# A change to a kernel

A Trainium2 kernel in Tile. Each change is traced through the code before it is run; then its result is given, and at the end why.

## The inputs

From the reference program:

~~~python
D_MODEL = 1024
BATCH = 1
SEQ = 512
DEPTH = 2
DEC_BATCH = 1
DEC_SEQ = 32
PAST_LEN = 256
CHUNK = 64
Q_BLOCK = 128
MIX_WIDTH = D_MODEL
FOX_HEADS = 8
FOX_HEAD_DIM = MIX_WIDTH // 2 // FOX_HEADS
FOX_WIDTH = FOX_HEADS * FOX_HEAD_DIM
MLA_HEADS = 4
MLA_NOPE_DIM = 128
MLA_ROPE_DIM = 64
MLA_V_DIM = MIX_WIDTH // 2 // MLA_HEADS
MLA_WIDTH = MLA_HEADS * MLA_V_DIM
MLA_Q_RANK = 256
MLA_KV_RANK = 128
ROPE_THETA = 10000.0
N_MEM = 256
X_HEADS = 4
X_HEAD_DIM = D_MODEL // X_HEADS
D_FF = 4 * D_MODEL
EPS = 1e-6
FORGET_BIAS = 2.0
IN_SPLITS = [FOX_WIDTH, 2 * FOX_WIDTH, 3 * FOX_WIDTH, 3 * FOX_WIDTH + FOX_HEADS,
             3 * FOX_WIDTH + FOX_HEADS + MLA_Q_RANK,
             3 * FOX_WIDTH + FOX_HEADS + MLA_Q_RANK + MLA_KV_RANK]
IN_COLS = 3 * FOX_WIDTH + FOX_HEADS + MLA_Q_RANK + MLA_KV_RANK + MLA_ROPE_DIM
kernel_name = "hybrid_fox_mla_streaming_encoder_step"
~~~

The reference program's inputs, by name, type and shape:

~~~text
x_prompt: float32 [1, 512, 1024]
x_sample: float32 [1, 32, 1024]
mem_prompt: float32 [1, 256, 1024]
cache_fox_k: float32 [2, 1, 256, 8, 64]
cache_fox_v: float32 [2, 1, 256, 8, 64]
cache_fox_logf: float32 [2, 1, 256, 8]
cache_mla_ckv: float32 [2, 1, 256, 128]
cache_mla_krope: float32 [2, 1, 256, 64]
cache_mem_k: float32 [2, 1, 256, 4, 256]
cache_mem_v: float32 [2, 1, 256, 4, 256]
norm_mix: float32 [2, 1024]
w_in: float32 [2, 1024, 1992]
b_forget: float32 [2, 8]
mla_q_norm: float32 [2, 256]
w_uq: float32 [2, 256, 768]
mla_kv_norm: float32 [2, 128]
w_ukv: float32 [2, 128, 1024]
w_out: float32 [2, 1024, 1024]
norm_cross: float32 [2, 1024]
norm_mem: float32 [2, 1024]
w_xq: float32 [2, 1024, 1024]
w_mk: float32 [2, 1024, 1024]
w_mv: float32 [2, 1024, 1024]
w_xo: float32 [2, 1024, 1024]
norm_mlp: float32 [2, 1024]
w_up: float32 [2, 1024, 4096]
w_down: float32 [2, 4096, 1024]
norm_final: float32 [1024]
~~~

## The kernel

This version passes the check below. Parts that the changes do not touch are left out, as marked.

~~~python
from contextlib import ExitStack
import numpy as np
import concourse.bass as bass
import concourse.tile as tile
from concourse import mybir
F32 = mybir.dt.float32
F32R = mybir.dt.float32r
BF16 = mybir.dt.bfloat16
AF = mybir.ActivationFunctionType
ALU = mybir.AluOpType
AX = mybir.AxisListType
L = 2
# ... lines 13 to 15 left out
NT = NP + NS
PAST = 256
HALF = NT // 2
# ... lines 19 to 24 left out
G_MIX, G_CROSS, G_MEM, G_MLP, G_FIN = 0, 16, 32, 48, 64
# ... lines 26 to 28 left out
GATE = slice(64, 96)
def halves(ap):
    return ap.rearrange("p (a b) -> p a b", a=2)
class Program:
    def __init__(self, ctx, tc, io):
        self.ctx, self.tc, self.nc, self.io = ctx, tc, tc.nc, io
        self.order = []
        self.raw = {}
# ... lines 37 to 39 left out
    def setup(self):
# ... lines 41 to 45 left out
        self.tp = ctx.enter_context(tc.tile_pool(name="tp", bufs=5))
        self.rp = ctx.enter_context(tc.tile_pool(name="rp", bufs=2))
# ... lines 48 to 69 left out
    def open_mixers(self, l):
# ... lines 71 to 77 left out
        self.mla_ctx, p = self.pool(f"mla{l}", "right")
# ... lines 79 to 111 left out
    def late_loads(self):
# ... lines 113 to 117 left out
        self.mask_f = self.t_tile("maskf")
        nc.sync.dma_start(out=self.mask_f[:, :288], in_=io["masks"])
    def late_constants(self):
# ... lines 121 to 123 left out
    def load_weights(self, upto):
        while self.n_loaded <= min(upto, len(self.order) - 1):
# ... lines 126 to 128 left out
            t = self.wraw.tile([128, 1024], F32, tag="raw", name="raw")
            self.nc.sync.dma_start(out=t[:, :n], in_=ap)
            self.raw[i] = t
            self.n_loaded += 1
    def split_piece(self, i, j):
        nc = self.nc
        self.load_weights(i)
        _, pieces, spare = self.order[i]
        out = self.split.setdefault(i, [None] * len(pieces))
        if out[j] is not None:
            return
        off, n = sum(pieces[:j]), pieces[j]
        if spare:
# ... lines 142 to 145 left out
        r = self.raw[i][:, off:off + n]
        nc.scalar.copy(h[:, :n], r)
# ... lines 148 to 150 left out
        if None not in out:
            self.raw.pop(i)
            self.n_split += 1
            self.load_weights(self.n_split + 1)
    def split_weights(self, upto, part=None):
        upto = min(upto, len(self.order) - 1)
        while self.n_split <= upto:
            i = self.n_split
            for j in range(len(self.order[i][1])):
                if part is not None and i == upto and j >= part:
                    return
                self.split_piece(i, j)
    def add_weights(self, ap, pieces, spare=False):
        self.order.append((ap, pieces, spare))
        return len(self.order) - 1
    def mm3(self, outs, wh, wl, ah, al, cols, start, stop):
        nc = self.nc
        trio = ((wl, ah), (wh, ah), (wh, al))
        for n, (w, a) in enumerate(trio):
            for o, (c0, c1) in zip(outs, cols):
                nc.tensor.matmul(o, w, a[:, c0:c1], start=start and n == 0, stop=stop and n == 2)
    def dense(self, ap, m, ah, al, evac, ntok=NT, kt=KT, ahead=1, spare=False, turns=False):
        per = 512 // m if m == 128 else kt // 2
        idx = self.add_weights(ap, [per * m] * (kt // per), spare)
        cols = [(0, HALF), (HALF, NT)] if ntok == NT else [(0, ntok)]
        st = {}
        def step(k, part=range(2)):
            if k == 0 and part[0] == 0:
                if ahead:
                    self.split_weights(idx)
                st["w"] = self.split[idx]
                if spare:
                    st["ps"] = [self.ps_t.tile([128, 512], F32, tag="pt", name="pds") for _ in range(2)]
                else:
                    st["ps"] = self.ps_d.tile([128, 2, 512], F32, tag="d", name="pd")
            if ahead and k in (1, 4):
# ... lines 187 to 189 left out
            outs = [(st["ps"][j][:m] if spare else st["ps"][:m, j])[:, :c1 - c0] for j, (c0, c1) in enumerate(cols)
                    if j in part]
            self.mm3(outs, h[:, o:o + m], lo[:, o:o + m], ah(k), al(k), [c for j, c in enumerate(cols) if j in part],
# ... lines 193 to 195 left out
        if turns:
            steps = []
            for j in range(2):
                steps += [(0.35, lambda k=k, j=j: step(k, [j])) for k in range(kt)]
                steps += [(0, lambda j=j: evac(j, st["ps"]))]
            return steps
        cost = 0.7 if ntok == NT else 0.33
        return [(cost, lambda k=k: step(k)) for k in range(kt)] + [(0, lambda: evac(st["ps"]))]
    def rsqrt(self, out, acc, scale, eps_col, eps, cols=((0, HALF), (HALF, NT))):
        nc = self.nc
        parts = []
        for c0, c1 in cols:
            ps = self.ps_s.tile([128, 512], F32, tag="s", name="pn")
            nc.tensor.matmul(ps[:, :c1 - c0], self.ones, acc[:, c0:c1], start=True, stop=True)
            parts.append((ps[:, :c1 - c0], slice(c0, c1)))
        n = cols[-1][1]
        l = self.t_tile("lt")
        for ps, c in parts:
            nc.scalar.activation(l[:, c], ps, AF.Ln, bias=self.eps[:, eps_col:eps_col + 1], scale=scale)
        nc.scalar.activation(out[:, :n], l[:, :n], AF.Exp, scale=-0.5)
        for ps, c in parts:
            nc.vector.scalar_tensor_tensor(l[:, c], ps, eps / scale, out[:, c], ALU.add, ALU.mult)
        nc.vector.scalar_tensor_tensor(l[:, :n], l[:, :n], -0.5 * scale, out[:, :n], ALU.mult, ALU.mult)
        nc.vector.scalar_tensor_tensor(out[:, :n], l[:, :n], 1.5, out[:, :n], ALU.add, ALU.mult)
    def split_x(self, k, goff):
# ... lines 221 to 223 left out
        nc.scalar.activation(self.Ah[:, k], x, AF.Copy, scale=g)
        nc.vector.scalar_tensor_tensor(self.Al[:, k], x, g, self.Ah[:, k].bitcast(F32), ALU.mult, ALU.subtract)
    def prep(self, k, goff):
        self.split_x(k, goff)
        self.square(k)
    def square(self, k):
# ... lines 230 to 234 left out
        else:
            sq = self.tp.tile([128, NT], F32, tag="t", name="sq")
            nc.scalar.activation(sq, x, AF.Square)
            nc.gpsimd.tensor_tensor(self.acc, self.acc, sq, ALU.add)
    def norm(self):
        self.R = self.rp.tile([128, NT], F32, tag="r", name="R")
        self.rsqrt(self.R, self.acc, 1.0 / D, 0, EPS)
    def softmax(self, ps, rows, n, P):
        nc = self.nc
        nm = self.sm.tile([128, 1], F32, tag="nm", name="nm")
        nc.vector.tensor_reduce(nm[:rows], ps[:rows, :n], AX.X, ALU.max, negate=True)
        ss = self.sm.tile([128, 1], F32, tag="ss", name="ss")
        nc.scalar.activation(P[:rows, :n], ps[:rows, :n], AF.Exp, bias=nm[:rows], accum_out=ss[:rows])
        return P, rows, n, ss
    def scale(self, P, rows, n, ss):
        nc = self.nc
        ri = self.sm.tile([128, 1], F32, tag="ri", name="ri")
        nc.vector.reciprocal(ri[:rows], ss[:rows])
        nc.vector.tensor_scalar(P[:rows, :n], P[:rows, :n], ri[:rows], None, ALU.mult)
# ... lines 254 to 256 left out
    def put_mixed(self, kt, cols, ps, rows=slice(0, 128)):
        nc = self.nc
        nc.scalar.copy(self.Bh[rows, kt, cols], ps)
        nc.vector.tensor_tensor(self.Bl[rows, kt, cols], ps, self.Bh[rows, kt, cols].bitcast(F32), ALU.subtract)
    def transposed(self, P, i, PT):
# ... lines 262 to 266 left out
        nc.scalar.copy(PT[:, 0:n, i * 128:(i + 1) * 128], pt[:, 0:n])
# ... lines 268 to 272 left out
    def sample_transposed(self, P, rows):
# ... lines 274 to 276 left out
        nc.tensor.transpose(pt[:32, 0, :rows], P[:rows, 0:32], self.ident[:rows, :rows])
        for j in range(2):
            nc.tensor.transpose(pt[:, 1 + j, :rows], P[:rows, 32 + j * 128:160 + j * 128], self.ident[:rows, :rows])
        v = PTs[:, :3 * rows].rearrange("p (b r) -> p b r", b=3)
        nc.scalar.copy(v[:32, 0], pt[:32, 0, :rows])
        nc.vector.tensor_copy(v[:, 1:3], pt[:, 1:3, :rows])
        return v
    def fox(self, l, pair, F):
        nc = self.nc
        st = {}
        units = []
        for hh in range(2):
            for i in range(4):
                def first(hh=hh, i=i):
# ... lines 291 to 293 left out
                    for m, (q, k, r) in enumerate(((self.Q1, self.K1, 96), (self.Q2, self.K2, 128))):
# ... lines 295 to 297 left out
                def mid(hh=hh, i=i):
                    st[hh, i] = self.scale(*st[hh, i])
# ... lines 300 to 303 left out
                units.append([first, mid, second, []])
        def last():
            pv = self.ps_t.tile([128, 512], F32, tag="pt", name="pv")
            blocks = [list(self.pv_blocks(st["PT", hh])) for hh in range(2)]
# ... lines 308 to 311 left out
            self.put_mixed(pair, slice(0, 512), pv)
# ... lines 313 to 321 left out
        def smid():
            st["s"] = self.scale(*st["s"])
        def ssecond():
            st["sT"] = self.sample_transposed(st.pop("s"), 64)
        def slast():
# ... lines 327 to 332 left out
            self.put_mixed(pair, slice(NP, NT), o)
        units.append([sfirst, smid, ssecond, [slast]])
        return units
    def mla(self, l, pair, F):
        nc = self.nc
        st = {}
        units = []
        for hh in range(2):
            for i in range(4):
                def first(hh=hh, i=i):
# ... lines 343 to 345 left out
                    for m, (q, r) in enumerate(((self.Qr1, 128), (self.Qr2, 64))):
# ... lines 347 to 350 left out
                def mid(hh=hh, i=i):
                    st[hh, i] = self.scale(*st[hh, i])
# ... lines 353 to 356 left out
                def last(hh=hh):
# ... lines 358 to 360 left out
                    self.put_mixed(4 + 2 * pair + hh, slice(0, 512), pv)
                units.append([first, mid, second, [last] if i == 3 else []])
        def sfirst():
            ps = self.ps_s.tile([128, 512], F32, tag="s", name="Ss")
            for hh in range(2):
                r = slice(64 * hh, 64 * hh + 64)
# ... lines 367 to 370 left out
        def smid():
            st["s"] = self.scale(*st["s"])
        def ssecond():
            st["sT"] = self.sample_transposed(st.pop("s"), 64)
        def slast():
# ... lines 376 to 380 left out
                                     start=b == 0, stop=b == 2)
            kt = 4 + 2 * pair
            ob = o[:, 0:2, :32]
            nc.scalar.copy(self.Bh[:, kt:kt + 2, NP:NT], ob)
            nc.vector.tensor_tensor(self.Bl[:, kt:kt + 2, NP:NT], ob, self.Bh[:, kt:kt + 2, NP:NT].bitcast(F32), ALU.subtract)
        units.append([sfirst, smid, ssecond, [slast]])
        return units
    def cross(self, l, h, F):
        nc = self.nc
        st = {}
        units = []
        for i in range(4):
            def first(i=i):
                ps = self.ps_s.tile([128, 512], F32, tag="s", name="S")
                for k in range(2):
                    qh, ql = [x[:, i * 128:(i + 1) * 128] for x in F["q", h, k]]
                    kh, kl = self.KMh[:, 2 * h + k], self.KMl[:, 2 * h + k]
                    for m, (a, b) in enumerate(((ql, kh), (qh, kh), (qh, kl))):
                        nc.tensor.matmul(ps[:, :256], a, b, start=k == 0 and m == 0, stop=k == 1 and m == 2)
                st[i] = self.softmax(ps, 128, 256, self.p_tile())
            def mid(i=i):
                st[i] = self.scale(*st[i])
            def second(i=i):
                if i == 0:
                    st["PT"] = [self.cross_pool.tile([128, 2, 512], F32R, tag=n, name=n, bufs=2) for n in ("PTh", "PTl")]
                P = st.pop(i)
                pt = self.ps_t.tile([128, 4, 128], F32, tag="pt", name="pt")
                for j in range(2):
                    nc.tensor.transpose(pt[:, j], P[:, j * 128:(j + 1) * 128], self.ident)
                ph, pl = [x[:, :, i * 128:(i + 1) * 128] for x in st["PT"]]
                nc.scalar.copy(ph, pt[:, 0:2])
                nc.vector.tensor_tensor(pl, pt[:, 0:2], ph.bitcast(F32), ALU.subtract)
            units.append([first, mid, second, []])
        def last(m):
            pv = self.ps_t.tile([128, 512], F32, tag="pt", name="pv")
            for j in range(2):
                c = slice(h * 256 + m * 128, h * 256 + (m + 1) * 128)
                vh, vl = self.VMh[:, j, c], self.VMl[:, j, c]
                ph, pl = [x[:, j] for x in st["PT"]]
                for n, (a, b) in enumerate(((vl, ph), (vh, ph), (vh, pl))):
                    nc.tensor.matmul(pv, a, b, start=j == 0 and n == 0, stop=j == 1 and n == 2)
            self.put_mixed(2 * h + m, slice(0, 512), pv)
        units[-1][3] = [lambda: last(0), lambda: last(1)]
        if h % 2 == 1:
            def sfirst():
                ps = self.ps_s.tile([128, 512], F32, tag="s", name="Ss")
                for hh in range(2):
                    for k in range(2):
                        nc.tensor.matmul(ps[32 * hh:32 * hh + 32, :256], F["qs", h - 1 + hh, k],
                                         F["ck", h - 1 + hh][:, k * 256:(k + 1) * 256], start=k == 0, stop=k == 1)
                st["s"] = self.softmax(ps, 64, 256, self.p_tile())
            def smid():
                st["s"] = self.scale(*st["s"])
            def ssecond():
                P = st.pop("s")
                pt = self.ps_t.tile([128, 4, 128], F32, tag="pt", name="pts")
                PTs = self.pp.tile([128, 192], F32, tag="pts", name="PTs", bufs=1)
                for j in range(2):
                    nc.tensor.transpose(pt[:, j, :64], P[:64, j * 128:(j + 1) * 128], self.ident[:64, :64])
                v = PTs[:, :128].rearrange("p (b r) -> p b r", b=2)
                nc.scalar.copy(v, pt[:, 0:2, :64])
                st["sT"] = v
            def slast():
                o = self.ps_t.tile([128, 4, 128], F32, tag="pt", name="os")
                for hh in range(2):
                    for m in range(2):
                        for j in range(2):
                            c = j * 256 + m * 128
                            nc.tensor.matmul(o[:, 2 * hh + m, :32], F["cv", h - 1 + hh][:, c:c + 128],
                                             st["sT"][:, j, 32 * hh:32 * hh + 32], start=j == 0, stop=j == 1)
                kt = 2 * (h - 1)
                ob = o[:, :, :32]
                nc.scalar.copy(self.Bh[:, kt:kt + 4, NP:NT], ob)
                nc.vector.tensor_tensor(self.Bl[:, kt:kt + 4, NP:NT], ob,
                                        self.Bh[:, kt:kt + 4, NP:NT].bitcast(F32), ALU.subtract)
            units.insert(4 if h == 1 else 0, [sfirst, smid, ssecond, [slast]])
# ... lines 457 to 467 stand in the diff
    def rope(self, t, rows, out):
        nc = self.nc
        n = rows // 32
        sw = self.tp.tile([128, NT], F32, tag="t", name="sw")
        for b in range(n):
            s = b ^ 1
# ... lines 474 to 489 stand in the diff
        nc.sync.dma_start(out=LF[f, NT:NK], in_=io["c_logf"][l])
        a, e = self.CC[:, 0:NT], self.qn[0]
        nc.vector.tensor_scalar(a[f], st["kr"][f], self.g[f, G_BF + l:G_BF + l + 1], None, ALU.add)
        nc.vector.scalar_tensor_tensor(e[f], a[f], -1.0, a[f], ALU.mult, ALU.min)
        nc.scalar.activation(e[f], e[f], AF.Exp)
        nc.scalar.activation(e[f], e[f], AF.Ln, bias=1.0)
    def gate_sums(self, l, st):
        nc, io = self.nc, self.io
        LF, C, f = self.Kn[0], self.Kn[1], GATE
        nc.vector.scalar_tensor_tensor(LF[f, 0:NT], self.CC[f, 0:NT], 0.0, self.qn[0][f], ALU.min, ALU.subtract)
        nc.sync.dma_start(out=io["o_lf"][l], in_=LF[64:72, 0:NT])
        nc.vector.tensor_tensor_scan(C[f, 0:NP], LF[f, 0:NP], LF[f, 0:NP], 0.0, ALU.add, ALU.bypass)
        nc.vector.tensor_tensor_scan(C[f, NT:NK], LF[f, NT:NK], LF[f, NT:NK], 0.0, ALU.add, ALU.bypass)
        nc.vector.tensor_tensor_scan(C[f, NP:NT], LF[f, NP:NT], LF[f, NP:NT], C[f, NK - 1:NK], ALU.add, ALU.bypass)
        for c, h in ((slice(0, NP), self.Qr1[0]), (slice(NP, NK), self.Qr1[1])):
            h = h[f, :c.stop - c.start]
            nc.scalar.copy(h, C[f, c])
            nc.vector.tensor_scalar(self.CC[f, c], h.bitcast(F32), self.c[f, C_SIGN:C_SIGN + 1], None, ALU.mult)
            nc.vector.scalar_tensor_tensor(self.CC[f, c], C[f, c], self.c[f, C_LO:C_LO + 1], self.CC[f, c],
                                           ALU.mult, ALU.add)
    def rotary_key(self, l, st):
        self.rope(st["kr"], 64, st["kr"][0:64])
        for r in range(2):
            self.nc.sync.dma_start(out=self.KRs[64 * r:64 * r + 64, NS:], in_=self.io["c_kr"][l])
    def split_kr(self, l, st):
        nc, kr = self.nc, st.pop("kr")
        nc.sync.dma_start(out=self.io["o_kr"][l], in_=kr[0:64])
        nc.sync.dma_start(out=self.KRs[0:64, 0:NS], in_=kr[0:64, NP:NT])
        nc.sync.dma_start(out=self.KRs[64:128, 0:NS], in_=kr[0:64, NP:NT])
        nc.scalar.copy(self.KR1[0:64], kr[0:64, 0:NP])
        nc.vector.tensor_tensor(self.KR1[64:128], kr[0:64, 0:NP], self.KR1[0:64].bitcast(F32), ALU.subtract)
    def gate_rows(self, pair, keys):
        f = GATE
        a, b = (C_KA, C_KC) if keys else (C_QA, C_QC)
        for hh in range(2):
            parts = ((self.K1, 0, NP), (self.Ks, NP, NK)) if keys else ((self.Q1, 0, NP), (self.Qs, NP, NT))
            h = 2 * pair + hh
            for out, c0, c1 in parts:
                self.nc.gpsimd.tensor_scalar(out[hh][f], self.CC[f, c0:c1], self.c[f, a:a + 1],
                                             self.c[f, b + h:b + h + 1], ALU.mult, ALU.add)
    def evac_fox_k(self, l, pair, ps):
        nc, io = self.nc, self.io
        t = self.t_tile("kt")
        self.scaled(t, ps, self.R, slice(0, 128))
        nc.sync.dma_start(out=io["o_fk"][l, 2 * pair:2 * pair + 2].rearrange("h d t -> (h d) t"), in_=t)
        for hh in range(2):
            h, r = 2 * pair + hh, slice(64 * hh, 64 * hh + 64)
            K1, K2, Ks = self.K1[hh], self.K2[hh], self.Ks[hh]
            nc.sync.dma_start(out=Ks[0:64, NS:], in_=io["c_fk"][l, h])
            nc.scalar.copy(K1[0:64], t[r, 0:NP])
            nc.vector.tensor_copy(K2[64:128], t[r, 0:NP])
            nc.vector.tensor_tensor(K2[0:64], t[r, 0:NP], (K2[64:128] if hh else K1[0:64]).bitcast(F32), ALU.subtract)
            nc.scalar.copy(Ks[0:64, 0:NS], t[r, NP:NT])
    def evac_fox_q(self, l, pair, ps):
        nc = self.nc
        for hh in range(2):
            h = 2 * pair + hh
            Q1, Q2, Qs = self.Q1[hh], self.Q2[hh], self.Qs[hh]
            t = self.t_tile("qt")
            self.scaled(t[0:64], ps, self.R, slice(64 * hh, 64 * hh + 64), 0.125)
            nc.scalar.copy(Q1[0:64], t[0:64, 0:NP])
            nc.scalar.copy(Q2[0:64], t[0:64, 0:NP])
            nc.vector.tensor_tensor(Q2[64:128], t[0:64, 0:NP], Q1[0:64].bitcast(F32), ALU.subtract)
            nc.scalar.copy(Qs[0:64], t[0:64, NP:NT])
    def evac_fox_v(self, l, pair, F, ps):
        nc, io = self.nc, self.io
        t = self.t_tile("vt")
        self.scaled(t, ps, self.R, slice(0, 128))
        nc.sync.dma_start(out=io["o_fv"][l, pair], in_=t)
        V = self.fox_pool.tile([128, 7, 128], F32, tag="v", name="V", bufs=2)
        nc.sync.dma_start(out=V[:, 5:7], in_=io["c_fv"][l, pair])
        F["v"], F["vt"] = V, t
    def turn_fox_v(self, F):
        nc = self.nc
        V, t = F["v"], F.pop("vt")
        pt = self.ps_t.tile([128, 4, 128], F32, tag="pt", name="ptv")
        for j in range(4):
            nc.tensor.transpose(pt[:, j], t[:, j * 128:(j + 1) * 128], self.ident)
        nc.scalar.copy(V[:, 0:4], pt)
        pt2 = self.ps_t.tile([128, 512], F32, tag="pt", name="ptv2")
        nc.tensor.transpose(pt2[:32, :128], t[:, NP:NT], self.ident)
        nc.vector.tensor_copy(V[:32, 4], pt2[:32, :128])
    def evac_cq(self, l, j, st, ps):
        nc = self.nc
# ... lines 574 to 581 stand in the diff
        if j == 0:
            st["sq"] = self.t_tile("cqs")
            nc.scalar.activation(st["sq"], t, AF.Square)
        else:
            nc.scalar.activation(t, t, AF.Square)
            nc.gpsimd.tensor_tensor(st["sq"], st["sq"], t, ALU.add)
    def norm_cq(self, st):
        st["Rq"] = self.rp.tile([128, NT], F32, tag="r", name="Rq")
        self.rsqrt(st["Rq"], st["sq"], 0.75, 1, 192.0 * EPS)
    def evac_ckv(self, st, ps):
        t = st["ckv"] = self.t_tile("ckv")
        self.scaled(t, ps, self.R, slice(0, 128))
        self.nc.scalar.activation(self.qn[1], t, AF.Square)
    def norm_ckv(self, st):
        st["Rk"] = self.t_tile("Rk")
        self.rsqrt(st["Rk"], self.qn[1], 1.0 / 128, 0, EPS)
    def split_ckv(self, l, st):
        nc, t, past = self.nc, st.pop("ckv"), st.pop("past")
        nc.vector.scalar_tensor_tensor(t, t, self.g[:, G_KV + l:G_KV + l + 1], st.pop("Rk"), ALU.mult, ALU.mult)
        nc.sync.dma_start(out=self.io["o_ckv"][l], in_=t)
        for blk, c, x in ((2, slice(0, NP), t[:, 0:NP]), (3, slice(0, NS), t[:, NP:NT]),
                          (3, slice(NS, NK - NP), past[:, :PAST])):
            nc.scalar.copy(self.Bh[:, blk, c], x)
            nc.vector.tensor_tensor(self.Bl[:, blk, c], x, self.Bh[:, blk, c].bitcast(F32), ALU.subtract)
    def uq_job(self, l, pair, F, st):
        idx = self.add_weights(self.io["w_uq"][l, pair], [384, 384])
        def step(m):
            self.split_weights(idx + m // 2, None if m == 0 else 1)
            ps = self.ps_d.tile([128, 2, 512], F32, tag="d", name="pd")
            cols = [(0, HALF), (HALF, NT)]
            outs = [ps[:, j, :HALF] for j in range(2)]
            for k in range(2):
                h, lo = self.split[idx][k]
                c = slice(m * 128, (m + 1) * 128)
                self.mm3(outs, h[:, c], lo[:, c], self.Bh[:, 6 + k], self.Bl[:, 6 + k], cols, k == 0, k == 1)
            if m:
                self.scaled(self.qn[m - 1], ps, st["Rq"], slice(0, 128))
            else:
                t = F["qr"] = self.t_tile("qr")
                self.scaled(t, ps, st["Rq"], slice(0, 128))
                self.rope(t, 128, t)
            if m == 2:
                self.split.pop(idx)
        return [(1.4, lambda m=m: step(m)) for m in range(3)]
    def split_qr(self, F):
        nc, t = self.nc, F.pop("qr")
        for hh in range(2):
            r = slice(64 * hh, 64 * hh + 64)
            Q1, Q2 = self.Qr1[hh], self.Qr2[hh]
            nc.scalar.copy(Q1[0:64], t[r, 0:NP])
            nc.vector.tensor_copy(Q1[64:128], t[r, 0:NP])
            nc.vector.tensor_tensor(Q2[0:64], t[r, 0:NP], Q1[r].bitcast(F32), ALU.subtract)
        nc.scalar.copy(self.qrs, t[:, NP:NT])
    def ukv_job(self, l, pair, F, st):
        idx = self.add_weights(self.io["w_ukv"][l, pair], [512])
        nc = self.nc
        toks = [(2, 0, 128), (2, 128, 256), (2, 256, 384), (2, 384, 512), (3, 0, NS), (3, NS, NS + 128), (3, NS + 128, NK - NP)]
        def kstep(hh):
            self.split_weights(idx + hh, 1)
            (h, lo), = self.split[idx]
            c = slice(hh * 128, (hh + 1) * 128)
            ps = self.ps_d.tile([128, 2, 512], F32, tag="d", name="pd")
            for j, n in enumerate((NP, NK - NP)):
                self.mm3([ps[:, j, :n]], h[:, c], lo[:, c], self.Bh[:, 2 + j], self.Bl[:, 2 + j], [(0, n)], True, True)
            nc.scalar.copy(self.Kn[hh][:, :NP], ps[:, 0, :NP])
            nc.vector.tensor_copy(self.Kn[hh][:, NP:], ps[:, 1, :NK - NP])
        def vstep(tt):
            (h, lo), = self.split[idx]
            if tt == 0:
                F["v"] = [self.mla_pool.tile([128, 7, 128], F32, tag="v", name="V", bufs=2) for _ in range(2)]
            ps = self.ps_d.tile([128, 2, 512], F32, tag="d", name="pd")
            for j in range(2):
                if tt + j >= 7:
                    break
                b, c0, c1 = toks[tt + j]
                o = ps[:c1 - c0, j, :256]
                trio = ((self.Bl, h), (self.Bh, h), (self.Bh, lo))
                for n, (a, w) in enumerate(trio):
                    nc.tensor.matmul(o, a[:, b, c0:c1], w[:, 256:512], start=n == 0, stop=n == 2)
            for hh in range(2):
                eng = nc.scalar.copy if hh == 0 else nc.vector.tensor_copy
                if tt == 4:
                    eng(F["v"][hh][:32, 4], ps[:32, 0, hh * 128:(hh + 1) * 128])
                    eng(F["v"][hh][:, 5], ps[:, 1, hh * 128:(hh + 1) * 128])
                elif tt == 6:
                    eng(F["v"][hh][:, 6], ps[:, 0, hh * 128:(hh + 1) * 128])
                else:
                    eng(F["v"][hh][:, tt:tt + 2], ps[:, :, hh * 128:(hh + 1) * 128])
            if tt == 2:
                self.split_weights(idx + 1)
            if tt == 6:
                self.split.pop(idx)
        return [(1.0, lambda: kstep(0)), (1.0, lambda: kstep(1))] + [(0.65, lambda tt=tt: vstep(tt)) for tt in (0, 2, 4, 6)]
    def mem_load(self, c):
        self.mt[c] = self.t_tile("mem", 512)
        self.nc.sync.dma_start(out=self.mt[c], in_=self.io["memT"][:, 2 * c:2 * c + 2].rearrange("p a t -> p (a t)"))
    def mem_prep(self, l, k):
# ... lines 679 to 682 left out
        nc.scalar.activation(self.Ah[:, k, :NMEM], m, AF.Copy, scale=g)
        nc.vector.scalar_tensor_tensor(self.Al[:, k, :NMEM], m, g, self.Ah[:, k, :NMEM].bitcast(F32),
                                       ALU.mult, ALU.subtract)
    def mem_square(self, k):
# ... lines 687 to 690 left out
        else:
            nc.scalar.activation(m, m, AF.Square)
            nc.gpsimd.tensor_tensor(self.Rm, self.Rm, m, ALU.add)
    def mem_norm(self):
        self.rsqrt(self.Rm, self.Rm, 1.0 / D, 0, EPS, ((0, NMEM),))
    def evac_mk(self, l, m, ps):
        nc, io = self.nc, self.io
        t = self.t_tile("mk", NMEM)
        nc.vector.tensor_tensor(t, ps[:, 0, :NMEM], self.Rm, ALU.mult)
        nc.sync.dma_start(out=io["o_mk"][l, m], in_=t)
        nc.scalar.copy(self.KMh[:, m], t)
        nc.vector.tensor_tensor(self.KMl[:, m], t, self.KMh[:, m].bitcast(F32), ALU.subtract)
    def evac_mv(self, l, m, ps):
        nc, io = self.nc, self.io
        t = self.mvt = self.t_tile("mv", NMEM)
        nc.vector.tensor_tensor(t, ps[:, 0, :NMEM], self.Rm, ALU.mult)
        nc.sync.dma_start(out=io["o_mv"][l, m], in_=t)
    def turn_mv(self, m):
# ... lines 709 to 713 left out
        nc.scalar.copy(vh, pt[:, 0:2])
        nc.vector.tensor_tensor(vl, pt[:, 0:2], vh.bitcast(F32), ALU.subtract)
    def evac_xq(self, l, m, F, ps):
        nc, io, p = self.nc, self.io, self.cross_pool
        t = self.t_tile("xq")
        self.scaled(t, ps, self.R, slice(0, 128), 0.0625)
        h, k = divmod(m, 2)
        qh, ql = F["q", h, k] = [p.tile([128, NP], F32R, tag="q", name=n, bufs=8) for n in ("qh", "ql")]
        nc.scalar.copy(qh, t[:, :NP])
# ... lines 723 to 731 left out
    def evac_x(self, m, goff, ps):
        nc = self.nc
        x = halves(self.X[:, m])
        nc.vector.tensor_tensor(x, ps[:, :, :HALF], x, ALU.add)
        if goff is None:
# ... lines 737 to 742 left out
    def finish(self, j, ps):
        nc = self.nc
        c, m = slice(j * HALF, (j + 1) * HALF), KT - 1
        x = self.X[:, m, c]
        nc.vector.tensor_tensor(x, ps[:, j, :HALF], x, ALU.add)
        self.sq[j] = self.t_tile("sqf", HALF)
        nc.scalar.activation(self.sq[j], x, AF.Square)
        nc.vector.tensor_tensor(self.sq[j], self.sq[j], self.acc[:, c], ALU.add)
        nc.scalar.mul(x, x, self.g[:, G_FIN + m:G_FIN + m + 1])
    def final_norm(self, j):
        nc = self.nc
        c = slice(j * HALF, (j + 1) * HALF)
        R = self.rp.tile([128, NT], F32, tag="r", name="R")
        self.rsqrt(R, self.sq[j], 1.0 / D, 0, EPS, ((0, HALF),))
        o = self.io["o_y"].rearrange("k p t -> p k t")
        for k0, n, eng in ((0, 2, 0), (2, 2, 1), (4, 2, 1), (6, 2, 1)) if j == 0 else (
                (6, 1, 1), (0, 2, 0), (2, 2, 0), (7, 1, 1), (4, 2, 0)):
            for k in range(k0, k0 + n):
                e = nc.gpsimd if eng else nc.vector
                e.tensor_tensor(self.X[:, k, c], self.X[:, k, c], R[:, :HALF], ALU.mult)
            nc.sync.dma_start(out=o[:, k0:k0 + n, c], in_=self.X[:, k0:k0 + n, c])
    def evac_up(self, j, ps):
        nc = self.nc
        t = self.t_tile("up")
        nc.vector.scalar_tensor_tensor(halves(t), ps[:, :, :HALF], 0.0, halves(self.R), ALU.max, ALU.mult)
        nc.scalar.activation(self.Bh[:, j], t, AF.Square)
        nc.gpsimd.tensor_tensor(t, t, t, ALU.mult)
        self.up[j] = t
    def rest_up(self, j):
        self.nc.vector.tensor_tensor(self.Bl[:, j], self.up.pop(j), self.Bh[:, j].bitcast(F32), ALU.subtract)
    def then(self, steps):
        for c, f in steps:
            self.D.append((c, f))
            self.now += c
    def stream(self, groups, end):
        units, t = [], []
        for us, t0, t1 in groups:
            d = (t1 - t0) / len(us)
            for n, u in enumerate(us):
                units.append(u)
                t.append((t0 + (n + 0.5) * d, d))
        for _ in range(3):
            t.append((t[-1][0] + t[-1][1], t[-1][1]))
        N = len(units)
        for n, (at, d) in enumerate(t):
            if n < N:
                self.events.append((at, units[n][0]))
            if 1 <= n < N + 1:
                self.events.append((at, units[n - 1][1]))
            if 2 <= n < N + 2:
                self.events.append((at + 0.35 * d, units[n - 2][2]))
            for k, f in enumerate(units[n - 3][3] if n >= 3 else []):
                self.events.append((at + (0.5 + 0.45 * k) * d, f))
        assert self.events[-1][0] <= end
    def opening(self, jobs):
        def do(f, *a):
            self.then([(0, lambda: f(*a))])
        def mm(*steps):
            for j, k in steps:
                self.then(jobs[j][k:k + 1])
        do(self.split_x, 0, G_MIX)
        do(self.split_piece, 0, 0)
        mm((0, 0))
        do(self.split_piece, 0, 1)
        do(self.late_loads)
        for k in range(1, 6):
            do(self.split_x, k, G_MIX)
            if k < 5:
                do(self.square, k - 1)
            mm((0, k))
            if k == 1:
                do(self.split_piece, 1, 0)
                mm((1, 0))
            mm((1, k))
            if k == 3:
                do(self.split_piece, 1, 1)
            if k == 4:
                do(self.split_piece, 2, 0)
# ... lines 821 to 839 stand in the diff
        B = (lambda k: self.Bh[:, k], lambda k: self.Bl[:, k])
        Am = (lambda k: self.Ah[:, k, :NMEM], lambda k: self.Al[:, k, :NMEM])
        self.D, self.events, self.now, self.up, self.sq, self.mt = [], [], 0.0, {}, {}, {}
        def bind(f, *a):
            return lambda ps: f(*a, ps)
        def at(steps, n, f, *a):
            return steps[:n] + [(0, lambda: f(*a))] + steps[n:]
        def behind(j0, j1, f, n0, n1):
            return j0[:n0] + [(0, f)] + j0[n0:-1], j1[:n1] + [j0[-1]] + j1[n1:]
        for l in range(L):
            st = {}
            fox = [{} for _ in range(4)]
            mla = [{} for _ in range(2)]
            def win(m, evac, cols=128, **kw):
                src = io["w_tkf"][l] if m is None else io["w_in"][l, m]
                return self.dense(src, cols, *A, evac, **kw)
            def foxjobs(p):
                def rows(j, keys):
                    return j + [(0, lambda: self.gate_rows(p, keys))] if p else j
                def k():
                    return rows(win(p, bind(self.evac_fox_k, l, p)), True)
                def q():
                    return rows(win(4 + p, bind(self.evac_fox_q, l, p)), False)
                def v():
# ... lines 864 to 877 stand in the diff
                tkf, cq[0] = behind(tkf, cq[0], self.norm, 7, 2)
# ... lines 879 to 888 stand in the diff
            u0 = at(self.uq_job(l, 0, mla[0], st), 2, self.turn_fox_v, fox[0])
# ... lines 890 to 905 stand in the diff
            t4 = self.now
            self.then(f3[0])
            self.then(at(f3[1], 3, self.turn_fox_v, fox[3]))
            for c in range(3):
                self.then([(0, lambda c=c: self.mem_load(c))])
            for k, (c, f) in enumerate(f3[2]):
                self.then([(c, f)])
                if k < KT:
                    self.then([(0, lambda l=l, k=k: self.mem_prep(l, k))])
                    if l == 0 and k > 0:
                        self.then([(0, lambda k=k: self.mem_square(k - 1))])
                if k == 3:
                    self.then([(0, lambda: self.mem_load(3))])
            t5 = self.now
            self.then([(0, lambda l=l: self.open_mem(l))])
            if l == 0:
                self.then([(0, lambda: self.mem_square(7))])
            mem = [self.dense(io["w_mk"][l, m], 128, *Am, bind(self.evac_mk, l, m), NMEM) for m in range(8)]
            mem += [self.dense(io["w_mv"][l, m], 128, *Am, bind(self.evac_mv, l, m), NMEM) for m in range(8)]
            for m in range(7):
                mem[9 + m] = at(mem[9 + m], 4, self.turn_mv, m)
            if l == 0:
                mem[0], mem[1] = behind(mem[0], mem[1], self.mem_norm, 7, 2)
            for j in mem:
                self.then(j)
            self.stream([(self.fox(l, 0, fox[0]), t0, t1), (self.mla(l, 0, mla[0]), t1, t2),
                         (self.fox(l, 1, fox[1]), t2, t3), (self.mla(l, 1, mla[1]), t3, t4),
                         (self.fox(l, 2, fox[2]), t4, t4 + 10.5), (self.fox(l, 3, fox[3]), t5 + 3, t5 + 25)], self.now)
            self.then([(0, lambda l=l: self.open_cross(l))])
            wo = [self.dense(io["w_out"][l, m], 128, *B, bind(self.evac_x, m, G_CROSS + 8 * l)) for m in range(8)]
            wo[0] = at(wo[0], 3, self.turn_mv, 7)
            for j in wo:
                self.then(j)
            X = {}
            xq = [self.dense(io["w_xq"][l, m], 128, *A, bind(self.evac_xq, l, m, X)) for m in range(8)]
            xq[0], xq[1] = behind(xq[0], xq[1], self.norm, 7, 2)
            t = []
            for m, j in enumerate(xq):
                self.then(j)
                if m % 2 == 1:
                    t.append(self.now)
            xo = [self.dense(io["w_xo"][l, m], 128, *B, bind(self.evac_x, m, G_MLP + 8 * l), ahead=int(m != 1))
                  for m in range(8)]
            xo2 = len(self.order) - 6
            self.then(xo[0][:4] + xo[1][:4] + xo[0][4:6] + xo[1][4:6])
            t.append(self.now)
            self.then(at(xo[0][6:], 3, self.split_weights, xo2) + xo[1][6:])
            self.then([(0, self.close_cross)])
            for j in xo[2:]:
                self.then(j)
            t[4] = t[3] + (t[4] - t[3]) * 5 / 8.6
            self.stream([(self.cross(l, h, X), t[h] + (1.5 if h < 3 else 0.7), t[h + 1] + (1 if h < 2 else 0))
                         for h in range(4)], t[3] + 8.4)
            goff = G_MIX + 8 if l == 0 else G_FIN
            for grp in range(4):
                up = [self.dense(io["w_up"][l, 8 * grp + j], 128, *A, bind(self.evac_up, j)) for j in range(8)]
                if grp == 0:
                    up[0], up[1] = behind(up[0], up[1], self.norm, 7, 2)
                fin = [l == L - 1 and grp == 3 and m == KT - 1 for m in range(8)]
                down = [self.dense(io["w_down"][l, grp, m], 128, *B, self.finish if fin[m] else
                                   bind(self.evac_x, m, goff if grp == 3 else None), turns=fin[m]) for m in range(8)]
                jobs = up + down
                for j in range(8):
                    jobs[j + 1] = at(jobs[j + 1], 5 if grp == 0 and j == 0 else 3, self.rest_up, j)
                if fin[-1]:
                    jobs[-1] = at(jobs[-1], KT + 6, self.final_norm, 0) + [(0, lambda: self.final_norm(1))]
                for j in jobs:
                    self.then(j)
    def run(self):
        nc, io = self.nc, self.io
        self.setup()
        self.build()
        self.first_loads()
        events = sorted(self.events, key=lambda e: e[0])
        now, e = 0.0, 0
        for c, step in self.D:
            step()
            now += c
            while e < len(events) and events[e][0] <= now:
# ... lines 985 to 990 left out
def _blocks(w):
    l, kk, mm = w.shape
    return w.reshape(l, kk // 128, 128, mm // 128, 128).transpose(0, 3, 2, 1, 4).reshape(l, mm // 128, 128, kk)
def _layout(a):
# ... lines 995 to 1002 left out
    tkf = np.concatenate([w[:, :, 1928:1992]] + [w[:, :, 1536:1544]] * 4, 2)
    o["w_tkf"] = tkf.reshape(L, KT, 128, 96).transpose(0, 2, 1, 3).reshape(L, 128, KT * 96)
# ... lines 1005 to 1058 left out
def kernel(**inputs):
# ... lines 1060 to 1064 left out
    for name, a in arrays.items():
        io[name] = nc.dram_tensor(name, a.shape, mybir.dt.from_np(a.dtype), kind="ExternalInput").ap()
    for name, shape in _OUTS.items():
        io[name] = nc.dram_tensor(name, shape, F32, kind="ExternalOutput").ap()
# ... lines 1069 to 1072 left out
    def tokens(a, *shape):
        a = np.swapaxes(a, -1, -2)
        return [np.ascontiguousarray(a[..., s, :]).reshape(shape[0], 1, n, *shape[1:])
                for s, n in ((slice(0, NP), NP), (slice(NP, NT), NS))]
# ... lines 1077 to 1086 left out
~~~

## The check

Each version is built for the chip and then run in the instruction-level simulator with its race detector on. The run must end, and the outputs must be finite and agree with the reference within bounds. A version can fail by a data race, a semaphore race, a deadlock, NaN or inf, wrong values, a read of memory that it has not written, or a refusal by the build. The simulator fills memory that was never written with NaN and refuses most reads of bytes that still belong to an earlier tile. Tile gives a tile its slot at its first write; tiles of one tag take their slots in the order in which the code first writes them, while other ready work may be reordered; a deadlock over slots is found when the kernel is built. The race detector takes semaphore waits and drains, with what follows from them, as order. Queue order serves between TensorE's matmuls and transposes, except in the row-tile case below; on another engine it does not order a compute instruction's write after an earlier compute instruction's read, whatever the distance. It also counts as data races, when nothing orders them, two engines on one PSUM bank and 32-partition quadrant, reads included; two matmuls from different row tiles of one tiling mode into one bank and quadrant; and two Pool instructions in which different Q7 cores both read or both write the same 16 partitions, the cores being counted from each operand's start partition. A wait on an engine's compute instruction covers its earlier compute instructions. Most reads of SBUF or PSUM bytes last written under another tensor's name are refused, padding included.

## Change 1, to the kernel above

~~~diff
--- before.py
+++ after.py
@@ -457,11 +457,7 @@
         return units
     def scaled(self, out, ps, R, rows, scale=None):
         nc = self.nc
-        if isinstance(ps, list):
-            for j, p in enumerate(ps):
-                c = slice(j * HALF, (j + 1) * HALF)
-                nc.vector.tensor_tensor(out[:, c], p[rows, :HALF], R[rows, c], ALU.mult)
-        elif scale is None:
+        if scale is None:
             nc.vector.tensor_tensor(halves(out), ps[rows, :, :HALF], halves(R[rows]), ALU.mult)
         else:
             nc.vector.scalar_tensor_tensor(halves(out), ps[rows, :, :HALF], scale, halves(R[rows]), ALU.mult, ALU.mult)
@@ -474,16 +470,30 @@
             nc.scalar.copy(sw[32 * b:32 * b + 32], t[32 * s:32 * s + 32])
         cs = self.tp.tile([128, NT], F32, tag="t", name="cs")
         nc.sync.dma_start(out=cs[:rows], in_=self.io["cos"][:rows])
-        nc.gpsimd.tensor_tensor(t[:rows], t[:rows], cs[:rows], ALU.mult)
+        nc.vector.tensor_tensor(t[:rows], t[:rows], cs[:rows], ALU.mult)
         sn = self.tp.tile([128, NT], F32, tag="t", name="sn")
         nc.sync.dma_start(out=sn[:rows], in_=self.io["sin"][:rows])
         nc.gpsimd.tensor_tensor(sw[:rows], sw[:rows], sn[:rows], ALU.mult)
-        nc.gpsimd.tensor_tensor(out, t[:rows], sw[:rows], ALU.add)
+        nc.vector.tensor_tensor(out, t[:rows], sw[:rows], ALU.add)
     def t_tile(self, name, n=NT, dt=F32):
         return self.tp.tile([128, n], dt, tag="t", name=name)
+    def copy_out(self, ps, n):
+        t = self.t_tile("raw")
+        if isinstance(ps, list):
+            for j, p in enumerate(ps):
+                self.nc.scalar.copy(t[:n, j * HALF:(j + 1) * HALF], p[:n, :HALF])
+        else:
+            self.nc.scalar.copy(halves(t[:n]), ps[:n, :, :HALF])
+        return t
+    def take(self, x, rows):
+        if len(x.shape) == 2:
+            self.nc.vector.tensor_tensor(x[:rows], x[:rows], self.R[:rows], ALU.mult)
+            return x
+        t = self.t_tile("z")
+        self.scaled(t[:rows], x, self.R, slice(0, rows))
+        return t
     def evac_tkf(self, st, ps):
-        st["kr"] = self.t_tile("kr")
-        self.scaled(st["kr"][:96], ps, self.R, slice(0, 96))
+        st["kr"] = self.take(ps, 96)
     def gate(self, l, st):
         nc, io = self.nc, self.io
         LF, f = self.Kn[0], GATE
@@ -574,8 +584,7 @@
         if j == 0:
             st["past"] = self.p_tile()
             nc.sync.dma_start(out=st["past"][:, :PAST], in_=self.io["c_ckv"][l])
-        t = self.t_tile("cq")
-        self.scaled(t, ps, self.R, slice(0, 128))
+        t = self.take(ps, 128)
         g = self.g[:, G_Q + 2 * l + j:G_Q + 2 * l + j + 1]
         nc.scalar.activation(self.Bh[:, 6 + j], t, AF.Copy, scale=g)
         nc.vector.scalar_tensor_tensor(self.Bl[:, 6 + j], t, g, self.Bh[:, 6 + j].bitcast(F32), ALU.mult, ALU.subtract)
@@ -821,19 +830,15 @@
                 mm((2, 0), (2, 1), (2, 2), (2, 3))
                 do(self.split_piece, 2, 1)
                 do(self.square, 4)
+        for k in (6, 7):
+            do(self.split_x, k, G_MIX)
         for k in (5, 6, 7):
-            if k > 5:
-                do(self.split_x, k, G_MIX)
             do(self.square, k)
-        mm((2, 4), (2, 5))
-        do(self.norm)
-        mm((0, 6), (0, 7))
+        mm((2, 4), (2, 5), (0, 6), (0, 7))
         do(self.split_weights, 3)
-        self.then(jobs[0][-1:])
-        mm((1, 6), (1, 7))
-        self.then(jobs[1][-1:])
-        mm((2, 6), (2, 7))
-        self.then(jobs[2][-1:])
+        for j in range(3):
+            mm(*((j, 6), (j, 7))[2 * (j == 0):])
+            self.then(jobs[j][-1:])
     def build(self):
         io = self.io
         A = (lambda k: self.Ah[:, k], lambda k: self.Al[:, k])
@@ -864,14 +869,18 @@
                     return win(8 + p, bind(self.evac_fox_v, l, p, fox[p]))
                 return [f() for f in ((k, q, v) if p < 3 else (v, q, k))]
             self.then([(0, lambda l=l: self.open_mixers(l))])
-            first = dict(ahead=0) if l == 0 else {}
-            tkf = win(None, bind(self.evac_tkf, st), 96, **first)
-            cq = [win(12 + j, bind(self.evac_cq, l, j, st), **first, spare=l == 0 and j == 1) for j in range(2)]
+            evac = [bind(self.evac_tkf, st), bind(self.evac_cq, l, 0, st), bind(self.evac_cq, l, 1, st)]
+            first, raw, take = {}, [], evac
+            if l == 0:
+                first, take = dict(ahead=0), [lambda ps, n=n: raw.append(self.copy_out(ps, n)) for n in (96, 128, 128)]
+            tkf = win(None, take[0], 96, **first)
+            cq = [win(12 + j, take[1 + j], **first, spare=l == 0 and j == 1) for j in range(2)]
             ckv = win(14, bind(self.evac_ckv, st))
             f0 = foxjobs(0)
             if l == 0:
                 self.opening([tkf] + cq)
-                self.then([(0, self.late_constants)])
+                self.then([(0, self.late_constants), (0, self.norm)])
+                self.then([(0, lambda f=f, j=j: f(raw[j])) for j, f in enumerate(evac)])
                 tkf, cq = [], []
                 ckv = at(ckv, 3, self.gate, l, st)
             else:
@@ -879,10 +888,10 @@
                 cq[1] = at(cq[1], 4, self.gate, l, st)
             f0[0] = at(f0[0], 5, self.norm_cq, st)
             f0[1] = at(f0[1], 2, self.gate_sums, l, st)
-            f0[2] = at(f0[2], 7, self.split_ckv, l, st)
-            f0[2] = at(f0[2], 3, self.norm_ckv, st)
+            f0[2] = at(f0[2], 3, self.split_ckv, l, st)
             f0[2] = at(f0[2], 1, self.gate_rows, 0, False)
             f0[2] = at(f0[2], 0, self.gate_rows, 0, True)
+            f0[1] = at(f0[1], 6, self.norm_ckv, st)
             f0[1] = at(f0[1], 5, self.rotary_key, l, st)
             for j in [tkf] + cq + [ckv] + f0:
                 self.then(j)
@@ -890,16 +899,20 @@
             u0 = at(u0, 1, self.split_kr, l, st)
             t0 = self.now
             self.then(u0)
-            self.then(at(self.ukv_job(l, 0, mla[0], st), 5, self.split_qr, mla[0]))
-            t1 = self.now + 2
-            for j in foxjobs(1):
+            self.then(self.ukv_job(l, 0, mla[0], st))
+            t1 = self.now + 2.5
+            f1 = foxjobs(1)
+            f1[0] = at(f1[0], 2, self.split_qr, mla[0])
+            for j in f1:
                 self.then(j)
             u1 = at(self.uq_job(l, 1, mla[1], st), 2, self.turn_fox_v, fox[1])
             t2 = self.now
             self.then(u1)
-            self.then(at(self.ukv_job(l, 1, mla[1], st), 5, self.split_qr, mla[1]))
-            t3 = self.now + 2
-            for j in foxjobs(2):
+            self.then(self.ukv_job(l, 1, mla[1], st))
+            t3 = self.now + 2.5
+            f2 = foxjobs(2)
+            f2[0] = at(f2[0], 2, self.split_qr, mla[1])
+            for j in f2:
                 self.then(j)
             f3 = foxjobs(3)
             f3[0] = at(f3[0], 3, self.turn_fox_v, fox[2])
~~~

### Trace

1. Hunks in order.
   - `scaled` loses its list branch.
   - `rope` moves the `t*cs` multiply and the final add from Pool to VectorE. `copy_out` (PSUM to a `t` tile on ScalarE) and `take` are new, and `evac_tkf` uses `take`.
   - `evac_cq` uses `take`.
   - `opening` reorders `split_x` 6 and 7 and the squares, drops `do(self.norm)`, and keeps the three evacuations after `split_weights(3)`.
   - `build`, layer 0: the evacuations become `copy_out` into list `raw`; `norm` and the real evacuations follow `late_constants`.
   - `norm_ckv` moves into `f0[1]`, `split_ckv` to place 3 of `f0[2]`.
   - `split_qr` leaves `ukv_job` for place 2 of `f1[0]` and `f2[0]`; `t1` and `t3` become now+2.5.

2. Does anything still pass a list to `scaled`? Only `spare` makes `st["ps"]` a list, and `spare=l == 0 and j == 1` holds only for cq 1 of layer 0. Its callback is now `copy_out`, which tests `isinstance(ps, list)`. In layer 1 `take` gets `[128, 2, 512]`, of rank 3, and calls `scaled`. A raw tile is `[128, 544]`, rank 2, so it is multiplied in place.

3. Is the right `raw` list read? Steps run after `build` has finished both layers, so the name `raw` then denotes layer 1's empty list. The appending lambdas and `f(raw[j])` share that one variable, so the same list is filled and read. `n=n`, `f=f` and `j=j` are bound. Appends come in order tkf, cq0, cq1, giving widths 96, 128, 128 for indices 0, 1, 2. `bind(..., st)` binds layer 0's own `st` by value.

4. Written bytes: `copy_out` writes `t[:96]` for tkf, both halves 0..271 and 272..543. `take(x, 96)` touches only `x[:96]`; `gate` reads rows 64..95 and `rope` reads rows 0..63. All were written under this tile. cq tiles have all 128 rows. ScalarE reading fp32 PSUM into SBUF is legal.

5. Opening order by hand. Loop end: squares to 4. Then `split_x` 6 and 7, squares 5, 6, 7, and matmuls (2,4), (2,5), (0,6), (0,7). For j=0 the slice `[2*(True):]` is `[2:]`, which is empty; evacuation 0 runs. For j=1: (1,6), (1,7), evacuation; j=2 alike. Each job gets k=0..7 once. `self.R` is created by `norm` before any `take`, and `acc` holds all eight squares by then. The previous order had `norm` ahead of `late_constants`, so `norm` depends on nothing there; the body of `late_constants` is left out.

6. Slots of tag `t`, `bufs=5`. Can three raw tiles lock it? After the `sq` tiles drain: maskf, raw0, raw1, raw2 make 4. `norm` adds `lt`, making 5 even if maskf were still held. `lt` dies within `norm`. Then `cqs` is first written; raw1 dies after its square and raw2 after the Pool add. Left: kr (raw0) and cqs, then ckv for 3. No tile waits on work behind it.

7. Next trips in `f0`. `norm_cq` adds lt: kr, cqs, ckv, lt make 4; cqs then dies. List `f0[1]` becomes 0, 1, gate_sums, 2, 3, rotary, 4, norm_ckv, 5 and so on. `rope`: kr, ckv, sw, cs, sn make 5, once kt's readers finish. `norm_ckv` then writes `lt` (takes cs's slot after `t*cs`) and `Rk` (takes sw's or sn's). `evac_fox_q` adds two qt: kr, ckv, Rk, qt, qt make 5. `split_ckv` at place 3 of `f0[2]` pops Rk and ckv before vt is written.

8. `u0` step 0: kr, vt, qr, sw, cs are 5, and sn is a sixth. Does sn wait for ever? cs's last reader is the VectorE `t*cs`, which needs only the sw copies (readers of t) and the cs load; none needs sn. cs frees and sn is written. In `u1` kr is gone, so 5 suffice.

9. `rope` operands: `t[:rows]`, `cs[:rows]` and `sw[:rows]` all start at partition 0, so the two-input VectorE operations share a quadrant. The Trainium skill's VectorE page ties its two-instruction hang to inputs starting in different quadrants, which is absent here. The in-place write of `t` follows the ScalarE reads by Tile's tracked WAR; the add needs Pool's `sw` result through a tracked RAW. In `take`, `x` and `self.R` also start at 0.

10. `norm_ckv` earlier: it reads `qn[1]`, written by the `evac_ckv` square. `gate_sums` uses `qn[0]`; `uq_job` overwrites `qn` later. `split_ckv` needs `past`, loaded in `evac_cq` j=0, and writes Bh 2 and 3, first read by `ukv_job`.

11. Is `split_qr` too late? In `f1[0]` it follows two 0.7 steps, at now+1.4. The first mla unit is at t1+0.5d, beyond now+2.5, so Qr1, Qr2 and qrs are written first. For pair 1, mla(0)'s last `first` is at t2−0.5d, well ahead. Held qr costs one `t` slot through `ukv_job`, which takes none.

12. Does the shift of t1 let a fox(0) read meet new K1? Fox(0)'s last `first` is before now+2.5; `evac_fox_k` of pair 1 comes after 8 steps, at now+5.6. Is mla V (`bufs=2`) released before pair 1's `vstep`? Fox(1) spans 4.2+4.6+2.5=11.3, d=1.26; mla(0)'s final `slast` falls at t2+3d, about t2+3.8. `vstep(0)` runs after t2+4.2+2.0. Kn's pair 1 write is also past mla(0)'s score reads.

13. PSUM: `copy_out` reads what `scaled` read, once per tile, and frees `ps_d` and `ps_t` without waiting for R. Tile serializes ScalarE against the matmuls on those banks.

14. Weighing: the riskiest new access is the three raw tiles kept in the five-slot tag until `norm` gives R. It closes because `lt` is at most the fifth, and `take` works in place rather than claiming a new slot. The moved `split_qr` is closed by 1.4 < 2.5. Nothing met points to a failure; what remains is the unseen body of `late_constants`. The forecast is a pass.

Verdict before the run: it passes the check (chance of passing: 88 in 100).

### Result

The version passed the check.

## Why change 1 passed

A near version read memory that it had not written, or went out of bounds:

~~~text
RuntimeError: Attempt to read data for psum tensor pd_147 (id: 1) accessed memory that's partially uninitialized
~~~

From that version to this one:

~~~diff
--- before.py
+++ after.py
@@ -478,11 +478,11 @@
     def t_tile(self, name, n=NT, dt=F32):
         return self.tp.tile([128, n], dt, tag="t", name=name)
-    def copy_out(self, ps):
+    def copy_out(self, ps, n):
         t = self.t_tile("raw")
         if isinstance(ps, list):
             for j, p in enumerate(ps):
-                self.nc.scalar.copy(t[:, j * HALF:(j + 1) * HALF], p[:, :HALF])
+                self.nc.scalar.copy(t[:n, j * HALF:(j + 1) * HALF], p[:n, :HALF])
         else:
-            self.nc.scalar.copy(halves(t), ps[:, :, :HALF])
+            self.nc.scalar.copy(halves(t[:n]), ps[:n, :, :HALF])
         return t
     def take(self, x, rows):
@@ -873,5 +873,5 @@
             first, raw, take = {}, [], evac
             if l == 0:
-                first, take = dict(ahead=0), [lambda ps: raw.append(self.copy_out(ps))] * 3
+                first, take = dict(ahead=0), [lambda ps, n=n: raw.append(self.copy_out(ps, n)) for n in (96, 128, 128)]
             tkf = win(None, take[0], 96, **first)
             cq = [win(12 + j, take[1 + j], **first, spare=l == 0 and j == 1) for j in range(2)]
~~~

The easiest place to break was the new early evacuation of the first PSUM tile. In `dense`, the matmuls write `st["ps"][:m, j]`, and `win(None, take[0], 96, **first)` makes `m` 96. Rows 96 to 127 of that `pd` tile are therefore never written, while cq 0 and cq 1 fill all 128 rows.

`copy_out` keeps within this by `halves(t[:n]), ps[:n, :, :HALF]`, with `n` bound per job in `for n in (96, 128, 128)`. `take(x, 96)` then touches only the 96 copied rows.

The near version differs exactly there. One lambda served all three jobs, and `ps[:, :, :HALF]` read 128 rows of a tile with 96 written. Its message, a read of psum tensor `pd_147` that is "partially uninitialized", fits that line. The message does not name the reading instruction, but the lines that differ change the rows read for the tkf job alone, since `n` is 128 for the other two; the refused read is therefore the tkf copy. The rule, a refused read of unwritten memory, comes from the check and the message.

The raw tiles also fit the five `t` slots: `maskf`, three raw tiles and `lt` are five at most, and `take` works in place on a rank-2 tile.

On a chip. No chip run of this version is shown, and a pass in the simulator leaves that open.

The trace in hindsight. Steps 3 and 4 decided it: the widths 96, 128, 128 reach the right jobs, and nothing reads past row 95 of the tkf tile. Step 4 counted the SBUF rows; it never set the PSUM rows read against the `[:m]` that the matmuls write. Step 13 covers that only by "reads what `scaled` read", which was `slice(0, 96)`.

The recounts agree: five slots in step 6, 11.3 and 1.26 in step 12, 1.4 against 2.5 in step 11. Step 5 rested partly on the left-out body of `late_constants`; the pass settles that doubt, and the slot doubts of steps 6 to 8, for the build and simulator.

To carry over. When one copy-out helper replaces evacuations that each had their own row range, compare the rows it reads from PSUM with the rows each job's matmuls write, starting with the job narrower than 128.
